# Layered sequence model: gated recurrences, attention, convolution mixers and modulated feed-forward blocks

A Trainium2 kernel in raw Bass, and a series of changes to it. Each change is traced through the code, then its result is given.

Each engine runs its own instruction queue, and explicit semaphores order the queues. Weight units pass through a ring of `RING = 3` slots: ScalarE makes the high part `whi`, VectorE or GpSimd makes the remainder `wlo`, and in `job` TensorE sums three products of the split operands into the PSUM bank `L[0]` or `L[1]`. In the hg loop eight passes of a chunked gated recurrence run across ScalarE, VectorE and TensorE, with buffers alternating by pass parity. TensorE interleaves 24 `ada_h` units into these passes: from the second unit on, `modulate` first calls `turn`, which waits on `ada_out` until ScalarE has copied the previous unit's row. On ScalarE, `upto` makes the units up to v and, just before each one, calls `rows_out()` for the unit `RING` places earlier if that is the next ada unit.

## The inputs

The reference program's inputs, by name, type and shape:

~~~text
x: float32 [1, 256, 1024]
mem: float32 [1, 256, 1024]
norm_mix_g: float32 [2, 1024]
norm_ffn_g: float32 [2, 1024]
a_w_in: float32 [1, 1024, 3336]
a_gate_b: float32 [1, 8]
a_conv_w: float32 [1, 4, 1536]
a_conv_b: float32 [1, 1536]
a_head_g: float32 [1, 768]
a_w_out: float32 [1, 1024, 1024]
kv_norm_g: float32 [1024]
w_kv: float32 [1024, 1536]
b_w_in: float32 [1, 1024, 1024]
b_rel_bias: float32 [1, 12, 192]
b_w_out: float32 [1, 1024, 1024]
mem_w_kv: float32 [2, 1024, 512]
ffn_w_up: float32 [2, 1024, 5632]
ffn_conv_w: float32 [2, 3, 2816]
ffn_conv_b: float32 [2, 2816]
ffn_w_down: float32 [2, 2816, 1024]
final_g: float32 [1024]
c_2: float32 [1, 1024]
ctx_2: float32 [1, 256, 1024]
c_ctx_2: float32 [1024]
ada_w_2: float32 [2, 1024, 6144]
ada_b_2: float32 [2, 6144]
norm_mix_w_2: float32 [2, 1024]
norm_ffn_w_2: float32 [2, 1024]
ev_w_in_2: float32 [1, 1024, 4096]
ev_w_out_2: float32 [1, 1024, 1024]
na_rpb_2: float32 [1, 8, 15, 31]
hg_lb_logits_2: float32 [2, 2, 512]
hg_norm_w_2: float32 [1, 512]
od_w_in_2: float32 [1, 1024, 3072]
od_conv_w_2: float32 [1, 3, 1024]
od_conv_b_2: float32 [1, 1024]
od_w_out_2: float32 [1, 1024, 1024]
ffn_w_up_2: float32 [2, 1024, 5632]
ffn_conv_w_2: float32 [2, 3, 2816]
ffn_conv_b_2: float32 [2, 2816]
ffn_w_down_2: float32 [2, 2816, 1024]
final_norm_w_2: float32 [1024]
~~~

## The kernel

This version passes the check below. Parts that the changes do not touch are left out, as marked.

~~~python
import concourse.bass as bass
from concourse import mybir
from contextlib import ExitStack
FP = mybir.dt.float32
FR = mybir.dt.float32r
U32 = mybir.dt.uint32
ACT = mybir.ActivationFunctionType
ALU = mybir.AluOpType
AXX = mybir.AxisListType.X
P = 128
D = 1024
KB = D // P
T = 256
EPS = 1e-6
FF = 2816
NI = FF // 256
RING = 3
NEG = -1e30
MH, MD = 4, 192
BH = 12
HGH = 4
CH = 32
NCH = T // CH
STREAM = [
# ... lines 25 to 35 left out
class Job:
    def __init__(self, unit, kind, half, src, number, banked):
        self.unit, self.kind, self.half, self.src = unit, kind, half, src
        self.number, self.banked = number, banked
# ... lines 40 to 60 left out
JOBS, NU, LAST, ADA = plan()
MODS = [(n, j) for n in ADA for j in JOBS[n]]
ADA_UNITS = {j.unit for _, j in MODS}
VECS = {}
# ... lines 65 to 70 left out
NVEC = _at
CONS = {}
# ... lines 73 to 76 left out
NCON = _at
HCONS = {"m_f": (0, T), "m_b": (T, T), "scan_f": (512, 512), "scan_b": (1024, 512)}
def build(nc, io, out):
    JN = JOBS
    with ExitStack() as ctx:
        def sb(name, shape, dt=FP):
            return ctx.enter_context(nc.sbuf_tensor(name, shape, dt))
        def sem(name):
            return ctx.enter_context(nc.semaphore(name))
# ... lines 86 to 180 left out
        def vc(name, c=0, n=1):
            at = VECS[name][0] + c
            return vec[:, at:at + n]
        def cn(name):
            if name in HCONS:
                return idle(*HCONS[name])
            at, w = CONS[name]
            return con[:, at:at + w]
        def psum(name):
            return ctx.enter_context(nc.psum_tensor(name, [P, 512], FP))
        L = [psum("L0"), psum("L1")]
# ... lines 192 to 208 left out
        T_A = memory_tiles(0, qm)
        T_B = [tile(h, qb, bq, lambda p, c, w: bk[p, c, 0:w], P * (qb + 1),
# ... lines 211 to 213 left out
        T_N = [tile(h, qb, nq, lambda p, c, w: nk[p, c, 0:w], 512,
# ... lines 215 to 217 left out
        SB_, PT_, OB = [Dn[0], Dn[1], L[1]], [Dn[2], Dn[3]], [N0, L[0]]
# ... lines 219 to 222 left out
        out_done = sem("out_done")
        dve_step, act_step = sem("dve_step"), sem("act_step")
        R = {n: sem(n) for n in (
            "ones_set", "cc_ready", "sc_hi", "sc_lo", "ada_out", "ada_turned", "ctx_hi", "ctx_lo", "sq_done", "ss_done", "rv_done", "rs_done", "t_done",
            "h_hi_done", "h_lo_done", "x_ready", "mod_ready", "q_silu", "o_sig",
            "gate_tm", "gate_sum", "gate_T", "gate_in", "gate_e", "gate_l", "row_ready", "em_exp", "em_ready",
            "acol_T", "acol_ready", "ml_s", "ml_arg", "ml_e", "ml_mask", "ml_p", "ml_num", "ml_sq", "ml_ss",
            "ml_post", "ml_rv", "ml_rs", "ml_h", "mix_hi_done", "mix_lo_done", "ffn_act", "hdh_done", "hdl_done", "down_done",
            "at_sc", "at_max", "at_exp", "at_nrm", "at_tp", "at_pt", "at_o", "bias_ready", "hgf_sig", "hgq_silu",
            "lb_in", "lb_exp", "hg_fg", "hg_g", "hg_b", "hg_bd", "hg_e", "hg_kd", "hg_att", "hg_kdt",
            "hg_am", "hg_u", "hg_st", "hg_o", "hg_sq", "hg_ss", "hg_rv", "hg_rs", "hg_h", "od_h")}
        MIX = {"ml": 2, "memA": 4, "B": 12, "hg": 16, "na": 20, "od": 24}
        N_FINAL = 11
        def pieces(h):
            b = 3 * (h // 2)
            return (b, b + 1, 0) if h % 2 == 0 else (b + 2, b + 1, 64)
        def evacuated(name):
            j = JOBS[name][0]
            return j.banked
        def finished(name):
            return JOBS[name][-1].number + 1
        block = ctx.enter_context(nc.Block())
        @block.sync
# ... lines 246 to 262 left out
        def _(gp):
# ... lines 264 to 293 left out
            for j in JOBS["ada_h"]:
                lo(j)
            gp.wait_ge(R["mix_lo_done"], MIX["hg"])
            for half in range(2):
                for h in range(8):
# ... lines 299 to 302 left out
        def _(act):
            A = nc.scalar
# ... lines 305 to 310 left out
            def rows_out():
# ... lines 312 to 318 left out
                copied[0] += 1
            def upto(v):
                while made[0] <= min(v, NU - 1):
                    if copied[0] < len(MODS) and made[0] - RING == MODS[copied[0]][1].unit:
                        rows_out()
                    hi(made[0])
                    made[0] += 1
            def jobs(name, after=None):
                for n, j in enumerate(JOBS[name]):
                    upto(j.unit + 2)
                    if after:
                        act.wait_ge(job_evac, j.banked + 1)
                        after(n, j)
            def square(src, i):
# ... lines 333 to 338 left out
            def stat(src, ready):
                for i in range(4):
                    act.wait_ge(*ready(i))
                    square(src, i)
                root()
# ... lines 344 to 355 left out
            def ffn_parts(n):
                return lambda i: (R["x_ready"], 4 * n + i + 1)
            def attention(tl, t0, g0, ahead=False):
                n = len(tl)
                for i in range(n + 5):
                    if i < n:
                        a, g = tl[i], t0 + i
                        act.wait_ge(R["at_max"], g + 1)
                        if g >= 3:
                            act.wait_ge(R["at_tp"], g - 2)
                        A.activation(a["p"][g % 3][:, 0:a["w"]], SB_[g % 3][:, 0:a["w"]], ACT.Exp,
                                     bias=small[g % 3][:, 0:1], accum_out=small[g % 3][:, 1:2]) \
                            .then_inc(R["at_exp"], 1)
                    if 0 <= i - 2 < n:
                        a, g = tl[i - 2], t0 + i - 2
                        act.wait_ge(R["at_tp"], g + 1)
                        if g >= 2:
                            act.wait_ge(R["at_o"], g - 1)
                        A.activation(a["t"][g % 2][:, 0:a["w"]], PT_[g % 2][:, 0:a["w"]], ACT.Copy) \
                            .then_inc(R["at_pt"], 1)
                    if i >= 4 and (i - 4) % 4 == 3:
                        gg = (i - 4) // 4
                        act.wait_ge(R["at_o"], t0 + i - 3)
                        A.activation(mix_hi[:, tl[i - 4]["mix"], :], OB[(g0 + gg) % 2][:, 0:T], ACT.Copy) \
                            .then_inc(R["mix_hi_done"], 1)
                    if ahead and i < n and i % 2:
                        rows_out()
                        upto(made[0])
            def ffn(name, f, func):
                j0, u0, b0 = JOBS[name][0].number, JOBS[name][0].unit, JOBS[name][0].banked
                def wh(r, i):
                    s = (u0 + r) % RING
                    act.wait_ge(raw_full[s], i * 16 + 16 * ((u0 + r) // RING + 1))
                    act.wait_ge(job_done, i * 3 + (j0 + r - RING + 1))
                    A.activation(whi[s][:], raw[s][:], ACT.Copy).then_inc(unit_hi, 1)
                def gate(i):
                    act.wait_ge(job_evac, i * 2 + (b0 + 1))
                    A.activation(f_s, f_y, func).then_inc(R["ffn_act"], 1)
                def hidden(i, down):
                    act.wait_ge(job_evac, i * 2 + (b0 + 2))
                    if down is not None:
                        act.wait_ge(job_done, down)
                    A.activation(hd_hi[:], f_h, ACT.Copy).then_inc(R["hdh_done"], 1)
                upto(u0 + 2)
                gate(0)
                upto(u0 + 3)
                hidden(0, None)
                upto(u0 + 4)
                gate(1)
                upto(u0 + 5)
                upto(u0 + 6)
                hidden(1, j0 + 5)
                with act.Fori(2, NI - 1) as i:
                    wh(1, i)
                    gate(i)
                    wh(2, i)
                    wh(3, i)
                    hidden(i, i * 3 + (j0 + 2))
                made[0] = u0 + 3 * (NI - 1) + 1
                i = NI - 1
                upto(u0 + 3 * i + 1)
                gate(i)
                upto(u0 + 3 * i + 2)
                upto(u0 + 3 * i + 3)
                hidden(i, i * 3 + (j0 + 2))
# ... lines 421 to 515 left out
            jobs("e_hq", hq_silu(hq))
            jobs("e_hg", hq_silu(hg))
            act.wait_ge(R["lb_in"], 1)
            A.activation(lb[:, 0:2], lb[:, 0:2], ACT.Exp).then_inc(R["lb_exp"], 1)
            ada0 = JOBS["ada_h"][0].unit
            for e in range(2 * HGH + 2):
                s = e % 2
                if e < 2 * HGH:
                    act.wait_ge(R["hg_fg"], e + 1)
                    A.activation(s_b[s], s_fg[s], ACT.Ln).then_inc(R["hg_g"], 1)
                if 0 < e <= 2 * HGH:
                    act.wait_ge(R["hg_att"], e)
                    A.activation(s_kt.rearrange("p a b -> p (a b)"), Dn[1][:], ACT.Copy).then_inc(R["hg_kdt"], 1)
                if 0 < e <= 2 * HGH:
                    upto(ada0 + 3 * e)
                if e < 2 * HGH:
                    act.wait_ge(R["hg_b"], e + 1)
                    if e > 1:
                        act.wait_ge(R["hg_o"], e - 1)
                    A.activation(s_q[s], s_b[s][:, 0:T], ACT.Exp).then_inc(R["hg_e"], 1)
                    A.activation(s_k[s], s_b[s][:, 0:T], ACT.Exp, scale=-1.0).then_inc(R["hg_e"], 1)
                    ends = s_b[s][:, CH - 1:T:CH] if s == 0 else s_b[s][:, 0:T:CH]
                    A.activation(s_dec[s][:], ends, ACT.Exp).then_inc(R["hg_e"], 1)
                    act.wait_ge(R["hg_bd"], e + 1)
                    A.activation(s_bd[s], s_bd[s], ACT.Exp).then_inc(R["hg_e"], 1)
                if 0 < e <= 2 * HGH:
                    upto(ada0 + 3 * e + 1)
                if e >= 2 and e % 2 == 0:
                    h = e // 2 - 1
                    act.wait_ge(R["hg_o"], e)
                    A.activation(hf[0][:, h, 0:T], L[h % 2][:, 0:T], ACT.Square).then_inc(R["hg_sq"], 1)
                if e >= 3 and e % 2 == 1:
                    h = (e - 3) // 2
                    act.wait_ge(R["hg_rv"], h + 1)
                    A.activation(rs[:], var[:], ACT.Sqrt).then_inc(R["hg_rs"], 1)
                    act.wait_ge(R["hg_h"], h + 1)
                    A.activation(mix_hi[:, 4 + h, :], hf[0][:, h, T:512], ACT.Copy).then_inc(R["mix_hi_done"], 1)
                if e < 2 * HGH:
                    upto(ada0 + 3 * e + 2)
            rows_out()
            jobs("e_nq")
            jobs("e_nk")
            jobs("e_nv")
            attention(T_N, len(T_A) + len(T_B), 10)
            jobs("e_out", lambda n, j: square(x, n))
            root()
            apply(lambda k: mod[:, 0, 24 + k, 0:1])
            ffn("ffn2", 2, ACT.Gelu)
            stat(x, ffn_parts(2))
# ... lines 565 to 571 left out
            jobs("o_cu", o_round)
            jobs("o_out", lambda n, j: square(x, n))
            root()
            apply(lambda k: mod[:, 1, 24 + k, 0:1])
# ... lines 576 to 578 left out
        def _(dve):
            V = nc.vector
            steps, made, stats, applied, rounded = [0], [0], [0], [0], [0]
            def step(ins):
                ins.then_inc(dve_step, 1)
                steps[0] = steps[0] + 1
            def sync():
                dve.wait_ge(dve_step, steps[0])
            def lo(v):
                dve.wait_ge(unit_hi, v + 1)
                V.tensor_tensor(wlo[v % RING][:], raw[v % RING][:], whi[v % RING][:].bitcast(FP), ALU.subtract) \
                    .then_inc(unit_lo, 1)
            def upto(v):
                while made[0] <= min(v, NU - 1) and made[0] not in ADA_UNITS:
                    lo(made[0])
                    made[0] += 1
            def past_ada(name):
                assert made[0] == JOBS[name][0].unit
                made[0] = JOBS[name][-1].unit + 1
                dve.wait_ge(unit_lo, made[0])
                upto(made[0] + 1)
            def bank(j):
                return L[j.banked % 2]
            def jobs(name, evac, after={}):
                for n, j in enumerate(JOBS[name]):
                    upto(j.unit + 2)
                    dve.wait_ge(job_done, j.number + 1)
                    evac(n, j, bank(j)).then_inc(job_evac, 1)
                    if n in after:
                        after[n]()
            def pair(ap):
                return ap.rearrange("p (a b) -> p a b", b=T)
            def stat(dim=D):
                dve.wait_ge(R["ss_done"], stats[0] + 1)
                stats[0] += 1
                step(V.tensor_scalar(var[:], N0[:, 0:T], 1.0 / dim, EPS, ALU.mult, ALU.add))
                sync()
                V.reciprocal(var[:], var[:]).then_inc(R["rv_done"], 1)
# ... lines 617 to 651 left out
            def attention(tl, t0, g0, mixbase, ada=None):
                n = len(tl)
                for i in range(n + 4):
                    if i < n:
                        a, g = tl[i], t0 + i
                        dve.wait_ge(R["at_sc"], g + 1)
                        V.tensor_reduce(small[g % 3][:, 0:1], SB_[g % 3][:, 0:a["w"]], AXX, ALU.max, negate=True) \
                            .then_inc(R["at_max"], 1)
                    if 0 <= i - 1 < n:
                        a, g = tl[i - 1], t0 + i - 1
                        dve.wait_ge(R["at_exp"], g + 1)
                        step(V.reciprocal(small[g % 3][:, 2:3], small[g % 3][:, 1:2]))
                        sync()
                        p = a["p"][g % 3][:, 0:a["w"]]
                        V.tensor_scalar(p, p, small[g % 3][:, 2:3], None, ALU.mult).then_inc(R["at_nrm"], 1)
                    if i >= 4 and (i - 4) % 4 == 3:
                        gg = (i - 4) // 4
                        m = tl[i - 4]["mix"]
                        dve.wait_ge(R["mix_hi_done"], mixbase + gg + 1)
                        V.tensor_tensor(mix_lo[:, m, :], OB[(g0 + gg) % 2][:, 0:T], mix_hi[:, m, :].bitcast(FP),
                                        ALU.subtract).then_inc(R["mix_lo_done"], 1)
                    if ada and i == n:
                        past_ada(ada)
            def residual(name, gate=None):
                def evac(n, j, b):
                    if gate is None:
                        dst = x[:, 2 * n:2 * n + 2, :]
                        return V.tensor_tensor(dst, dst, pair(b[:]), ALU.add)
                    d = [x[:, 2 * n + c, :] for c in range(2)]
                    step(V.scalar_tensor_tensor(d[0], b[:, 0:T], gate(2 * n), d[0], ALU.mult, ALU.add))
                    return V.scalar_tensor_tensor(d[1], b[:, T:512], gate(2 * n + 1), d[1], ALU.mult, ALU.add)
                jobs(name, evac)
# ... lines 684 to 783 left out
            def gate_rows():
                dve.wait_ge(R["gate_T"], 1)
                step(V.tensor_copy(g_row[0:4, 0:2, :], N0[0:4, :].rearrange("p (a b) -> p a b", b=T)))
                sync()
                V.scalar_tensor_tensor(g4[2], g4[1], -1.0, g4[1], ALU.mult, ALU.min).then_inc(R["gate_in"], 1)
                step(V.tensor_scalar(g4[1], g4[1], 0.0, None, ALU.min))
            def gate_scans():
# ... lines 791 to 803 left out
            def gate_columns():
# ... lines 805 to 809 left out
                sync()
                V.tensor_scalar(g4[5], g4[5], 1e18, None, ALU.min).then_inc(R["em_ready"], 1)
            jobs("a_qk", qk_conv, {1: gate_bias, 5: gate_rows})
            jobs("a_v", lambda n, j, b: V.tensor_copy(av[:, :, 256 * n:256 * n + 256], pair(b[:])), {0: gate_scans})
# ... lines 814 to 865 left out
            for i in range(2):
# ... lines 867 to 869 left out
                V.tensor_tensor(mix_lo[:, b3, :], m_hm[:, b3, :], mix_hi[:, b3, :].bitcast(FP), ALU.subtract) \
                    .then_inc(R["mix_lo_done"], 1)
            attention(T_A, 0, 0, MIX["ml"], "ada_a")
            residual("a_out")
# ... lines 874 to 912 left out
            for d, name in ((0, "e_ff"), (1, "e_fb")):
                jobs(name, lambda n, j, b, d=d: V.tensor_copy(hf[d][:, n, :], b[:]))
            jobs("e_hi", lambda n, j, b: V.tensor_copy(hv[:, 2 * (n % 2):2 * (n % 2) + 2, 256 * (n // 2):256 * (n // 2) + 256],
                                                       pair(b[:])))
            jobs("e_hq", lambda n, j, b: V.tensor_copy(hq[:, 2 * n:2 * n + 2, :], pair(b[:])))
            jobs("e_hg", lambda n, j, b: V.tensor_copy(hg[:, 2 * n:2 * n + 2, :], pair(b[:])))
            lg = vc("hg_lb", 0, 16).rearrange("p (l d h) -> p l d h", l=2, d=2)
            step(V.tensor_tensor(lb[:, 2], lg[:, 0], lg[:, 1], ALU.max))
            sync()
            step(V.tensor_tensor(lb[:, 0], lg[:, 0], lb[:, 2], ALU.subtract))
            V.tensor_tensor(lb[:, 1], lg[:, 1], lb[:, 2], ALU.subtract).then_inc(R["lb_in"], 1)
            dve.wait_ge(R["lb_exp"], 1)
            step(V.tensor_tensor(lb[:, 3], lb[:, 0], lb[:, 1], ALU.add))
            sync()
# ... lines 927 to 933 left out
            sync()
            dve.wait_ge(ld["hcons"], 16)
            dve.wait_ge(R["hgf_sig"], 2 * HGH)
            dve.wait_ge(R["hgq_silu"], 4)
            chunk_mask = [cn("m_f"), cn("m_b")]
            resets = [cn("scan_f"), cn("scan_b")]
            def values(h):
                for tb in range(2):
                    for c in range(4):
                        step(V.tensor_scalar(s_vb[:, tb, c * P:c * P + P], hv[:, tb, h * P:h * P + P],
                                             cn("row4")[:, c:c + 1], None, ALU.mult))
            def forget(e):
                h, d = e // 2, e % 2
                V.tensor_scalar(s_fg[d], hf[d][:, h, :], lb[:, 3, d, h:h + 1], lb[:, 2, d, h:h + 1],
                                ALU.mult, ALU.add).then_inc(R["hg_fg"], 1)
            def mask(e):
                dve.wait_ge(R["hg_att"], e + 1)
                if e >= 2:
                    dve.wait_ge(R["hg_o"], e - 1)
                V.copy_predicated(s_am[e % 2], chunk_mask[e % 2].bitcast(U32), Dn[0][:, 0:T]) \
                    .then_inc(R["hg_am"], 1)
            def decays(e):
                d = e % 2
                dve.wait_ge(R["hg_g"], e + 1)
                order = (lambda ap: ap[:, ::-1]) if d else (lambda ap: ap)
                V.tensor_tensor_scan(order(s_b[d]), order(resets[d]), order(s_b[d]), 0.0, ALU.mult, ALU.add) \
                    .then_inc(R["hg_b"], 1)
                step(V.tensor_scalar(s_fg[d], s_fg[d], -1.0, 1.0, ALU.mult, ALU.add))
                dve.wait_ge(R["hg_b"], e + 1)
                c3 = s_b[d][:, 0:T].rearrange("p (c n) -> p c n", n=CH)
                end = c3[:, :, 0:1] if d else c3[:, :, CH - 1:CH]
                cend = s_b[d][:, T:T + 1] if d else s_b[d][:, 511:512]
                step(V.tensor_tensor(s_bd[d][:, 0:T].rearrange("p (c n) -> p c n", n=CH),
                                     end.to_broadcast([P, NCH, CH]), c3, ALU.subtract))
                V.tensor_tensor(s_bd[d][:, T:512], cend.to_broadcast([P, T]), s_b[d][:, T:512], ALU.subtract) \
                    .then_inc(R["hg_bd"], 1)
            def states(e):
                chunks = list(range(NCH))[::-1] if e % 2 else list(range(NCH))
                dve.wait_ge(R["hg_u"], e + 1)
                if e:
# ... lines 974 to 976 left out
                for a, b in zip(chunks[:-1], chunks[1:]):
                    ins = V.scalar_tensor_tensor(s_st[:, b, :], s_st[:, a, :], s_dec[e % 2][:, a:a + 1],
                                                 Dn[2 + a // 4][:, (a % 4) * P:(a % 4) * P + P], ALU.mult, ALU.add)
                    if b == chunks[-1]:
                        ins.then_inc(R["hg_st"], 1)
                    else:
                        step(ins)
                        sync()
            def decayed(e):
                h, d = e // 2, e % 2
                dve.wait_ge(R["hg_e"], 4 * e + 4)
                sync()
                step(V.tensor_tensor(s_q[d], s_q[d], hq[:, h, :], ALU.mult))
                step(V.tensor_tensor(s_k[d], s_k[d], s_fg[d][:, 0:T], ALU.mult))
                V.tensor_tensor(s_bd[d], s_bd[d], s_fg[d], ALU.mult).then_inc(R["hg_kd"], 1)
            values(0)
            passes = 2 * HGH
            for i in range(passes + 3):
                if i < passes:
                    forget(i)
                if i >= 4 and i % 2 == 0:
                    h = i // 2 - 2
                    dve.wait_ge(R["hg_rs"], h + 1)
                    step(V.scalar_tensor_tensor(hf[1][:, h, 0:T], L[h % 2][:, 0:T], vc("hg_w", h), rs[:],
                                                ALU.mult, ALU.mult))
                    sync()
                    V.tensor_tensor(hf[0][:, h, T:512], hf[1][:, h, 0:T], hg[:, h, :], ALU.mult) \
                        .then_inc(R["hg_h"], 1)
                if 0 < i <= passes:
                    mask(i - 1)
                if i < passes:
                    decays(i)
                if i >= 4 and i % 2 == 0:
                    dve.wait_ge(R["mix_hi_done"], MIX["B"] + h + 1)
                    V.tensor_tensor(mix_lo[:, 4 + h, :], hf[0][:, h, T:512], mix_hi[:, 4 + h, :].bitcast(FP),
                                    ALU.subtract).then_inc(R["mix_lo_done"], 1)
                if i >= 3 and i % 2:
                    h = (i - 3) // 2
                    dve.wait_ge(R["hg_ss"], h + 1)
                    step(V.tensor_scalar(var[:], N0[:, 0:T], 1.0 / P, EPS, ALU.mult, ALU.add))
                    sync()
                    V.reciprocal(var[:], var[:]).then_inc(R["hg_rv"], 1)
                if 0 < i <= passes:
                    states(i - 1)
                if i and i % 2 == 0 and i < passes:
                    values(i // 2)
                if i < passes:
                    decayed(i)
            past_ada("ada_h")
            modulation(1, [(3, 8, 0, "mix_w2", KB), (4, 32, 0, "ffn_w2", KB)])
            jobs("e_nq", lambda n, j, b: V.tensor_scalar(nq[:, 2 * n:2 * n + 2, :], pair(b[:]), 0.125, None, ALU.mult))
            jobs("e_nk", lambda n, j, b: V.tensor_copy(nk[:, n, :], b[:]))
            jobs("e_nv", lambda n, j, b: V.tensor_copy(nv[:, 2 * (n % 2):2 * (n % 2) + 2, 256 * (n // 2):256 * (n // 2) + 256],
                                                       pair(b[:])))
            dve.wait_ge(ld["nbias"], 16 * 16)
            V.tensor_tensor(nbias, nbias, cn("na").unsqueeze(1).to_broadcast([P, 48, 64]), ALU.add) \
                .then_inc(R["bias_ready"], 1)
            attention(T_N, len(T_A) + len(T_B), 10, MIX["hg"])
            residual("e_out", lambda k: mod[:, 0, 16 + k, 0:1])
            stat()
            apply(lambda k: gain[:, 2, k:k + 1], shift=lambda k: mod[:, 0, 24 + k, 0:1])
# ... lines 1038 to 1045 left out
            def short_conv(n):
                dve.wait_ge(job_evac, JOBS["o_cu"][2 * n + 1].banked + 1)
                at = VECS["od_conv"][0] + 8 * n
                if n:
                    dve.wait_ge(R["mix_lo_done"], MIX["na"] + n)
                step(conv(ocv, ocu, [(lambda c, o=o: vec[:, at + 4 * c + o:at + 4 * c + o + 1]) for o in range(3)],
                          lambda c: vec[:, at + 4 * c + 3:at + 4 * c + 4], CENTRED3))
                sync()
                V.tensor_tensor(ocv, ocv, ogb[:, 2 * n:2 * n + 2, :], ALU.mult).then_inc(R["od_h"], 1)
                dve.wait_ge(R["mix_hi_done"], MIX["na"] + n + 1)
                V.tensor_tensor(mix_lo[:, 2 * n:2 * n + 2, :], ocv, mix_hi[:, 2 * n:2 * n + 2, :].bitcast(FP),
                                ALU.subtract).then_inc(R["mix_lo_done"], 1)
            for n, j in enumerate(JOBS["o_cu"]):
                upto(j.unit + 2)
                dve.wait_ge(job_done, j.number + 1)
                c_or_u(n, j, bank(j)).then_inc(job_evac, 1)
                dve.wait_ge(job_evac, j.banked + 1)
                if n % 2:
                    short_conv(n // 2)
            residual("o_out", lambda k: mod[:, 1, 16 + k, 0:1])
            stat()
            apply(lambda k: gain[:, 4, k:k + 1], shift=lambda k: mod[:, 1, 24 + k, 0:1])
            ffn("ffn3", 3, CENTRED3, lambda k: mod[:, 1, 40 + k, 0:1])
            stat()
            apply(lambda k: vc("fin_w2", k), to_h=False)
        @block.tensor
        def _(pe):
            mm = nc.tensor.matmul
            stats, h_in = [0], [0]
            def mm3(dst, w, h, start, stop):
                for n, (a, b) in enumerate(((0, 0), (0, 1), (1, 0))):
                    ins = mm(dst, w[a], h[b], start=start and n == 0, stop=stop and n == 2, skip_group_check=True)
                return ins
            def job(j, first=False, h_base=None):
                s = j.unit % RING
                w = [r[s][:].rearrange("p (k n) -> p k n", n=256) for r in (whi, wlo)]
                rows = (mix_hi, mix_lo) if j.src == "mix" else (h_hi, h_lo)
                c0, cw = {"lat": (0, T), "mix": (0, T), "ctx": (T, T), "both": (0, 512)}[j.src]
                pe.wait_ge(unit_lo, j.unit + 1)
                if j.banked >= 2:
                    pe.wait_ge(job_evac, j.banked - 1)
                b = L[j.banked % 2]
                for part in range(1 if j.kind == "fm2" else 2):
                    for k in range(KB):
                        if first and part == 0 and h_base is not None:
                            pe.wait_ge(R["h_lo_done"], h_base + k + 1)
                        if j.kind in ("fm", "ffn"):
                            dst = b[:, part * T:part * T + T]
                            W = [q[:, k, part * P:part * P + P] for q in w]
                            H = [q[:, k, c0:c0 + cw] for q in rows]
                        elif j.kind == "fm2":
                            dst = b[:]
                            W = [q[:, k, j.half * P:j.half * P + P] for q in w]
                            H = [q[:, k, :] for q in rows]
                        else:
                            dst = b[:, part * 256:part * 256 + 256]
                            at = (c0 if j.kind == "tm" else j.half * T) + part * P
                            W = [q[:, k, at:at + P] for q in rows]
                            H = [q[:, k, :] for q in w]
                        ins = mm3(dst, W, H, k == 0, k == KB - 1)
                ins.then_inc(job_done, 1)
            def jobs(name, fresh=False, after={}):
                for n, j in enumerate(JOBS[name]):
                    job(j, n == 0, h_in[0] if fresh else None)
                    if n == 0 and fresh:
                        h_in[0] += KB
                    if n in after:
                        after[n]()
            def turn(n):
                pe.wait_ge(R["ada_out"], 2 * n + 2)
                name = MODS[n][0]
                for c in range(2):
                    ins = mm(m_cols[:, 2 * n + c, :], ada_row[name][c], cn("fold")[0:4], start=True,
                             stop=True)
                ins.then_inc(R["ada_turned"], 1)
            def modulate(name, u):
                v, n = JOBS[name][u].unit, ADA[name] + u
                if u:
                    turn(n - 1)
                pe.wait_ge(unit_lo, v + 1)
                for k in range(KB):
                    for q in (whi, wlo):
                        ins = mm(m_rows, sc_hl[:, k, :], q[v % RING][:, k * 256:k * 256 + 256],
                                 start=k == 0 and q is whi, stop=k == KB - 1 and q is wlo)
                ins.then_inc(job_done, 1)
            def sums(i):
                pe.wait_ge(R["sq_done"], 4 * stats[0] + i + 1)
                for k in (2 * i, 2 * i + 1):
                    ins = mm(N0[:, 0:T], ones[:, 0:P], sq[:, k, :], start=k == 0, stop=k == KB - 1)
                if i == 3:
                    ins.then_inc(R["ss_done"], 1)
                    stats[0] += 1
            def stat():
                for i in range(4):
                    sums(i)
            def residual(name):
                jobs(name, after={1: lambda: sums(0), 2: lambda: sums(1)})
                sums(2)
                sums(3)
            def attention(tl, t0, g0, mixbase, ada=None):
                n = len(tl)
                for i in range(n + 3):
                    if i < n:
                        a, g = tl[i], t0 + i
                        if g >= 3:
                            pe.wait_ge(R["at_exp"], g - 2)
                        b = SB_[g % 3]
                        ins = mm(b[:, 0:a["w"]], a["q"], a["k"], start=True, stop=a["bias"] is None)
                        if a["bias"] is not None:
                            ins = mm(b[:, 0:a["nb"]], cn("flip"), a["bias"], start=False, stop=True)
                        ins.then_inc(R["at_sc"], 1)
                    if 0 <= i - 2 < n:
                        a, g = tl[i - 2], t0 + i - 2
                        pe.wait_ge(R["at_nrm"], g + 1)
                        if g >= 2:
                            pe.wait_ge(R["at_pt"], g - 1)
                        for kb in range(a["w"] // P):
                            ins = nc.tensor.transpose(PT_[g % 2][:, kb * P:kb * P + P],
                                                      a["p"][g % 3][:, kb * P:kb * P + P], ident)
                        ins.then_inc(R["at_tp"], 1)
                    if i >= 3:
                        a, g = tl[i - 3], t0 + i - 3
                        gg = (i - 3) // 4
                        pe.wait_ge(R["at_pt"], g + 1)
                        if (i - 3) % 4 == 0 and gg >= 2:
                            pe.wait_ge(R["mix_lo_done"], mixbase + gg - 1)
                        pr, c = a["pr"], a["qb"] * P
                        dst = OB[(g0 + gg) % 2][pr:pr + 64, c:c + P]
                        for kb, v in enumerate(a["v"]):
                            ins = mm(dst, v, a["t"][g % 2][:, kb * P:kb * P + P], start=kb == 0,
                                     stop=kb == len(a["v"]) - 1)
                        ins.then_inc(R["at_o"], 1)
                    if ada and i < n and i % 2 == 0:
                        modulate(ada, i // 2)
                if ada:
                    turn(23)
            def ffn(name, f):
                jl = JOBS[name]
                j0, u0, b0 = jl[0].number, jl[0].unit, jl[0].banked
                def chunk(r, i, which):
                    s = (u0 + r) % RING
                    pe.wait_ge(unit_lo, i * 3 + (u0 + r + 1))
                    pe.wait_ge(job_evac, i * 2 + (b0 + which - 1))
                    b = L[(b0 + which) % 2]
                    w = [q[s][:].rearrange("p (k n) -> p k n", n=256) for q in (whi, wlo)]
                    for part in range(2):
                        for k in range(KB):
                            ins = mm3(b[:, part * T:part * T + T], [q[:, k, part * P:part * P + P] for q in w],
                                      [q[:, k, 0:T] for q in (h_hi, h_lo)], k == 0, k == KB - 1)
                    ins.then_inc(job_done, 1)
                def down(r, i, first=False):
                    s = (u0 + r) % RING
                    pe.wait_ge(unit_lo, i * 3 + (u0 + r + 1))
                    pe.wait_ge(R["hdl_done"], i + f * NI)
                    w = [q[s][:].rearrange("p (k n) -> p k n", n=D) for q in (whi, wlo)]
                    for kt in range(2):
                        for c in range(KB):
                            ins = mm3(Dn[c // 2][:, (c % 2) * T:(c % 2) * T + T],
                                      [q[:, kt, c * P:c * P + P] for q in w],
                                      [q[:, kt, :] for q in (hd_hi, hd_lo)],
                                      first and kt == 0 and c % 2 == 0, False)
                    ins.then_inc(job_done, 1)
                def last_down():
                    s = (u0 + 3 * NI - 1) % RING
                    pe.wait_ge(unit_lo, u0 + 3 * NI)
                    pe.wait_ge(R["hdl_done"], NI * (f + 1))
                    w = [q[s][:].rearrange("p (k n) -> p k n", n=D) for q in (whi, wlo)]
                    for c in range(KB):
                        for kt in range(2):
                            ins = mm3(Dn[c // 2][:, (c % 2) * T:(c % 2) * T + T],
                                      [q[:, kt, c * P:c * P + P] for q in w],
                                      [q[:, kt, :] for q in (hd_hi, hd_lo)], False, kt == 1)
                        if c % 2 and c < KB - 1:
                            ins.then_inc(R["down_done"], 1)
                    ins.then_inc(job_done, 1)
                job(jl[0], True, h_in[0])
                h_in[0] += KB
                for j in jl[1:4]:
                    job(j)
                down(1, 1, first=True)
                with pe.Fori(2, NI - 1) as i:
                    chunk(-1, i, 0)
                    chunk(0, i, 1)
                    down(1, i)
                i = NI - 1
                chunk(-1, i, 0)
                chunk(0, i, 1)
                down(1, i)
                last_down()
                stat()
# ... lines 1236 to 1278 left out
            def weighted(dst, lhs):
                mm(dst, lhs(0), m_p[:, 0:T], start=True, stop=False)
                return mm(dst[:, P:T], lhs(1), m_p[:, T:T + P], start=False, stop=True)
            pe.wait_ge(R["em_ready"], 1)
            pe.wait_ge(R["q_silu"], 6)
            pe.wait_ge(R["sc_lo"], 1)
            scores(0)
            for h in range(MH):
# ... lines 1287 to 1296 left out
                pe.wait_ge(R["ml_sq"], 2 * h + 2)
                mm(N0[:, 0:T], ones[:, 0:P], m_sq[:, 0, :], start=True, stop=False)
                mm(N0[:, 0:T], ones[hp, 0:P], m_sq[hp, 1, :], start=False, stop=True).then_inc(R["ml_ss"], 1)
                modulate("ada_a", 2 * h)
                modulate("ada_a", 2 * h + 1)
            turn(7)
            pe.wait_ge(R["mix_lo_done"], MIX["ml"])
            pe.wait_ge(job_evac, evacuated("a_out"))
            attention(T_A, 0, 0, MIX["ml"])
            pe.wait_ge(R["mix_lo_done"], MIX["memA"])
            residual("a_out")
            ffn("ffn0", 0)
            jobs("kv_k", fresh=True)
            jobs("kv_v")
            jobs("b_q", fresh=True)
            jobs("b_qm")
            pe.wait_ge(job_evac, evacuated("b_out"))
            pe.wait_ge(R["bias_ready"], 2)
            attention(T_B, len(T_A), 2, MIX["memA"], "ada_b")
            pe.wait_ge(R["mix_lo_done"], MIX["B"])
            residual("b_out")
            ffn("ffn1", 1)
            stat()
            stat()
            h_in[0] += KB
            pe.wait_ge(R["mod_ready"], 1)
            jobs("e_ff", fresh=True)
            jobs("e_fb")
            jobs("e_hi")
            jobs("e_hq")
# ... lines 1327 to 1331 left out
            for e in range(2 * HGH):
                h, d = e // 2, e % 2
                pe.wait_ge(R["hg_kd"], e + 1)
                for tb in range(2):
                    mm(Dn[0][:, tb * P:tb * P + P], s_k[d][:, tb * P:tb * P + P], s_q[d][:, tb * P:tb * P + P],
                       start=True, stop=True)
                for b in range(4):
                    ins = nc.tensor.transpose(Dn[1][:, b * P:b * P + P], s_bd[d][:, b * P:b * P + P], ident)
                ins.then_inc(R["hg_att"], 1)
                modulate("ada_h", 3 * e)
                if d == 0 and h:
                    head_sums(h - 1)
                pe.wait_ge(R["hg_kdt"], e + 1)
                for tb in range(2):
                    mm(Dn[1][:, 0:P], s_kt[:, 2 + tb, :], hv[:, 2 + tb, h * P:h * P + P], start=tb == 0,
                       stop=tb == 1)
                for tb in range(2):
                    ins = mm(Dn[2 + tb][:], s_kt[:, tb, :], s_vb[:, tb, :], start=True, stop=True)
                ins.then_inc(R["hg_u"], 1)
                modulate("ada_h", 3 * e + 1)
                pe.wait_ge(R["hg_am"], e + 1)
                pe.wait_ge(R["hg_st"], e + 1)
                if d == 0 and h >= 2:
                    pe.wait_ge(R["hg_h"], h - 1)
                for tb in range(2):
                    mm(L[h % 2][:, tb * P:tb * P + P], hv[:, tb, h * P:h * P + P], s_am[d][:, tb * P:tb * P + P],
                       start=d == 0 and tb == 0, stop=False, skip_group_check=True)
                for c in range(NCH):
                    ins = mm(L[h % 2][:, c * CH:c * CH + CH], s_st[:, c, :], s_q[d][:, c * CH:c * CH + CH],
                             start=False, stop=d == 1 and c == NCH - 1, skip_group_check=True)
                ins.then_inc(R["hg_o"], 1)
                modulate("ada_h", 3 * e + 2)
            head_sums(HGH - 1)
            turn(47)
            pe.wait_ge(R["mix_lo_done"], MIX["hg"])
            jobs("e_nq")
            jobs("e_nk")
            jobs("e_nv")
            pe.wait_ge(job_evac, evacuated("e_out"))
            pe.wait_ge(R["bias_ready"], 3)
            attention(T_N, len(T_A) + len(T_B), 10, MIX["hg"])
            pe.wait_ge(R["mix_lo_done"], MIX["na"])
            residual("e_out")
            ffn("ffn2", 2)
            jobs("o_b", fresh=True)
            jobs("o_cu")
            pe.wait_ge(R["mix_lo_done"], MIX["od"])
            residual("o_out")
            ffn("ffn3", 3)
def kernel(**inputs):
    import numpy as np
    import concourse.bacc as bacc
    from concourse.bass_utils import run_bass_kernel_spmd as run
    a = {k: np.asarray(v) for k, v in inputs.items()}
    def rows(m):
        return np.ascontiguousarray(m.T.reshape(KB, P, -1).transpose(1, 0, 2))
    def cols(v):
        v = v.reshape(v.shape[:-1] + (-1, P))
        return np.moveaxis(v, -1, 0)
    def units(w):
        n = w.shape[1] // 256
        return w.reshape(KB, P, n, 256).transpose(2, 1, 0, 3).reshape(n, P, 2048)
    def ffn_units(first, second, down):
        g, u = units(first), units(second)
        d = down.reshape(NI, 2, P, D).transpose(0, 2, 1, 3).reshape(NI, P, 2048)
        out = [g[0], u[0]]
# ... lines 1398 to 1419 left out
    CAUSAL, CENTRED = (2, 1, 0), (1, 0, 2)
# ... lines 1421 to 1447 left out
    consts = {
        "ident": np.eye(P, dtype=f32), "flip": np.eye(P, dtype=f32)[::-1], "causal": (q <= k).astype(f32),
        "m_f": np.tile((same & (q <= k)).astype(f32), (1, 2)), "m_b": np.tile((same & (q >= k)).astype(f32), (1, 2)),
# ... lines 1451 to 1465 left out
    for n in arrays:
        arrays[n] = np.ascontiguousarray(arrays[n])
        io[n] = nc.dram_tensor(f"in_{n}", arrays[n].shape, FP, kind="ExternalInput").ap()
    out = nc.dram_tensor("out_0", (P, KB, T), FP, kind="ExternalOutput").ap()
# ... lines 1470 to 1474 left out
~~~

## The check

Each version is built for the chip and then run in the instruction-level simulator with its race detector on. The run must end, and the outputs must be finite and agree with the reference within bounds. A version can fail by a data race (a PSUM bank conflict among them), a semaphore race, a deadlock, NaN or inf, wrong values, a read of memory that it has not written, or a refusal by the build. The simulator fills memory that was never written with NaN and refuses most reads of bytes that still belong to an earlier tile.

## Change 1, to the kernel above

This one passes the check and is taken as given; a later change starts from it.

~~~diff
--- before.py
+++ after.py
@@ -229,7 +229,7 @@
             "acol_T", "acol_ready", "ml_s", "ml_arg", "ml_e", "ml_mask", "ml_p", "ml_num", "ml_sq", "ml_ss",
             "ml_post", "ml_rv", "ml_rs", "ml_h", "mix_hi_done", "mix_lo_done", "ffn_act", "hdh_done", "hdl_done", "down_done",
             "at_sc", "at_max", "at_exp", "at_nrm", "at_tp", "at_pt", "at_o", "bias_ready", "hgf_sig", "hgq_silu",
-            "lb_in", "lb_exp", "hg_fg", "hg_g", "hg_b", "hg_bd", "hg_e", "hg_kd", "hg_att", "hg_kdt",
+            "lb_in", "lb_exp", "hg_fg", "hg_g", "hg_b", "hg_bd", "hg_e", "hg_kd", "hg_vb", "hg_att", "hg_kdt",
             "hg_am", "hg_u", "hg_st", "hg_o", "hg_sq", "hg_ss", "hg_rv", "hg_rs", "hg_h", "od_h")}
         MIX = {"ml": 2, "memA": 4, "B": 12, "hg": 16, "na": 20, "od": 24}
         N_FINAL = 11
@@ -527,7 +527,7 @@
                     act.wait_ge(R["hg_att"], e)
                     A.activation(s_kt.rearrange("p a b -> p (a b)"), Dn[1][:], ACT.Copy).then_inc(R["hg_kdt"], 1)
                 if 0 < e <= 2 * HGH:
-                    upto(ada0 + 3 * e)
+                    upto(ada0 + 3 * e - 1)
                 if e < 2 * HGH:
                     act.wait_ge(R["hg_b"], e + 1)
                     if e > 1:
@@ -539,6 +539,7 @@
                     act.wait_ge(R["hg_bd"], e + 1)
                     A.activation(s_bd[s], s_bd[s], ACT.Exp).then_inc(R["hg_e"], 1)
                 if 0 < e <= 2 * HGH:
+                    upto(ada0 + 3 * e)
                     upto(ada0 + 3 * e + 1)
                 if e >= 2 and e % 2 == 0:
                     h = e // 2 - 1
@@ -550,8 +551,6 @@
                     A.activation(rs[:], var[:], ACT.Sqrt).then_inc(R["hg_rs"], 1)
                     act.wait_ge(R["hg_h"], h + 1)
                     A.activation(mix_hi[:, 4 + h, :], hf[0][:, h, T:512], ACT.Copy).then_inc(R["mix_hi_done"], 1)
-                if e < 2 * HGH:
-                    upto(ada0 + 3 * e + 2)
             rows_out()
             jobs("e_nq")
             jobs("e_nk")
@@ -940,8 +939,8 @@
             def values(h):
                 for tb in range(2):
                     for c in range(4):
-                        step(V.tensor_scalar(s_vb[:, tb, c * P:c * P + P], hv[:, tb, h * P:h * P + P],
-                                             cn("row4")[:, c:c + 1], None, ALU.mult))
+                        V.tensor_scalar(s_vb[:, tb, c * P:c * P + P], hv[:, tb, h * P:h * P + P],
+                                        cn("row4")[:, c:c + 1], None, ALU.mult).then_inc(R["hg_vb"], 1)
             def forget(e):
                 h, d = e // 2, e % 2
                 V.tensor_scalar(s_fg[d], hf[d][:, h, :], lb[:, 3, d, h:h + 1], lb[:, 2, d, h:h + 1],
@@ -1076,7 +1075,7 @@
                 for n, (a, b) in enumerate(((0, 0), (0, 1), (1, 0))):
                     ins = mm(dst, w[a], h[b], start=start and n == 0, stop=stop and n == 2, skip_group_check=True)
                 return ins
-            def job(j, first=False, h_base=None):
+            def job(j, first=False, h_base=None, mixed=None):
                 s = j.unit % RING
                 w = [r[s][:].rearrange("p (k n) -> p k n", n=256) for r in (whi, wlo)]
                 rows = (mix_hi, mix_lo) if j.src == "mix" else (h_hi, h_lo)
@@ -1089,6 +1088,8 @@
                     for k in range(KB):
                         if first and part == 0 and h_base is not None:
                             pe.wait_ge(R["h_lo_done"], h_base + k + 1)
+                        if first and part == 0 and mixed is not None:
+                            pe.wait_ge(R["mix_lo_done"], mixed(k))
                         if j.kind in ("fm", "ffn"):
                             dst = b[:, part * T:part * T + T]
                             W = [q[:, k, part * P:part * P + P] for q in w]
@@ -1104,9 +1105,9 @@
                             H = [q[:, k, :] for q in w]
                         ins = mm3(dst, W, H, k == 0, k == KB - 1)
                 ins.then_inc(job_done, 1)
-            def jobs(name, fresh=False, after={}):
+            def jobs(name, fresh=False, after={}, mixed=None):
                 for n, j in enumerate(JOBS[name]):
-                    job(j, n == 0, h_in[0] if fresh else None)
+                    job(j, n == 0, h_in[0] if fresh else None, mixed)
                     if n == 0 and fresh:
                         h_in[0] += KB
                     if n in after:
@@ -1138,8 +1139,10 @@
             def stat():
                 for i in range(4):
                     sums(i)
-            def residual(name):
-                jobs(name, after={1: lambda: sums(0), 2: lambda: sums(1)})
+            def residual(name, mixed):
+                if JOBS[name][0].banked % 2 == 0 and name != "o_out":
+                    pe.wait_ge(R["mix_lo_done"], mixed(KB - 1))
+                jobs(name, after={1: lambda: sums(0), 2: lambda: sums(1)}, mixed=mixed)
                 sums(2)
                 sums(3)
             def attention(tl, t0, g0, mixbase, ada=None):
@@ -1303,8 +1306,7 @@
             pe.wait_ge(R["mix_lo_done"], MIX["ml"])
             pe.wait_ge(job_evac, evacuated("a_out"))
             attention(T_A, 0, 0, MIX["ml"])
-            pe.wait_ge(R["mix_lo_done"], MIX["memA"])
-            residual("a_out")
+            residual("a_out", lambda k: MIX["ml"] + max(k - 5, 0))
             ffn("ffn0", 0)
             jobs("kv_k", fresh=True)
             jobs("kv_v")
@@ -1313,8 +1315,7 @@
             pe.wait_ge(job_evac, evacuated("b_out"))
             pe.wait_ge(R["bias_ready"], 2)
             attention(T_B, len(T_A), 2, MIX["memA"], "ada_b")
-            pe.wait_ge(R["mix_lo_done"], MIX["B"])
-            residual("b_out")
+            residual("b_out", lambda k: MIX["memA"] + k + 1)
             ffn("ffn1", 1)
             stat()
             stat()
@@ -1342,6 +1343,8 @@
                 if d == 0 and h:
                     head_sums(h - 1)
                 pe.wait_ge(R["hg_kdt"], e + 1)
+                if d == 0:
+                    pe.wait_ge(R["hg_vb"], 8 * h + 8)
                 for tb in range(2):
                     mm(Dn[1][:, 0:P], s_kt[:, 2 + tb, :], hv[:, 2 + tb, h * P:h * P + P], start=tb == 0,
                        stop=tb == 1)
@@ -1370,13 +1373,11 @@
             pe.wait_ge(job_evac, evacuated("e_out"))
             pe.wait_ge(R["bias_ready"], 3)
             attention(T_N, len(T_A) + len(T_B), 10, MIX["hg"])
-            pe.wait_ge(R["mix_lo_done"], MIX["na"])
-            residual("e_out")
+            residual("e_out", lambda k: MIX["hg"] + min(k + 1, 4))
             ffn("ffn2", 2)
             jobs("o_b", fresh=True)
             jobs("o_cu")
-            pe.wait_ge(R["mix_lo_done"], MIX["od"])
-            residual("o_out")
+            residual("o_out", lambda k: MIX["na"] + k // 2 + 1)
             ffn("ffn3", 3)
 def kernel(**inputs):
     import numpy as np
~~~

## Change 2, on top of change 1

~~~diff
--- before.py
+++ after.py
@@ -527,7 +527,7 @@
                     act.wait_ge(R["hg_att"], e)
                     A.activation(s_kt.rearrange("p a b -> p (a b)"), Dn[1][:], ACT.Copy).then_inc(R["hg_kdt"], 1)
                 if 0 < e <= 2 * HGH:
-                    upto(ada0 + 3 * e - 1)
+                    upto(ada0 + 3 * e)
                 if e < 2 * HGH:
                     act.wait_ge(R["hg_b"], e + 1)
                     if e > 1:
@@ -539,7 +539,6 @@
                     act.wait_ge(R["hg_bd"], e + 1)
                     A.activation(s_bd[s], s_bd[s], ACT.Exp).then_inc(R["hg_e"], 1)
                 if 0 < e <= 2 * HGH:
-                    upto(ada0 + 3 * e)
                     upto(ada0 + 3 * e + 1)
                 if e >= 2 and e % 2 == 0:
                     h = e // 2 - 1
@@ -1001,10 +1000,10 @@
                     sync()
                     V.tensor_tensor(hf[0][:, h, T:512], hf[1][:, h, 0:T], hg[:, h, :], ALU.mult) \
                         .then_inc(R["hg_h"], 1)
+                if i < passes:
+                    decays(i)
                 if 0 < i <= passes:
                     mask(i - 1)
-                if i < passes:
-                    decays(i)
                 if i >= 4 and i % 2 == 0:
                     dve.wait_ge(R["mix_hi_done"], MIX["B"] + h + 1)
                     V.tensor_tensor(mix_lo[:, 4 + h, :], hf[0][:, h, T:512], mix_hi[:, 4 + h, :].bitcast(FP),
@@ -1017,10 +1016,10 @@
                     V.reciprocal(var[:], var[:]).then_inc(R["hg_rv"], 1)
                 if 0 < i <= passes:
                     states(i - 1)
+                if i < passes:
+                    decayed(i)
                 if i and i % 2 == 0 and i < passes:
                     values(i // 2)
-                if i < passes:
-                    decayed(i)
             past_ada("ada_h")
             modulation(1, [(3, 8, 0, "mix_w2", KB), (4, 32, 0, "ffn_w2", KB)])
             jobs("e_nq", lambda n, j, b: V.tensor_scalar(nq[:, 2 * n:2 * n + 2, :], pair(b[:]), 0.125, None, ALU.mult))
~~~

It moves upto(ada0 + 3 * e) back ahead of ScalarE's exponentials and, on VectorE, puts decays before mask and decayed before values. Two things are to be checked: whether decays(i) overwrites s_b, s_fg and s_bd only after their earlier readers finish, without mask(i - 1)'s wait on hg_att, and whether s_vb is rewritten after its last reader and read only after its hg_vb count.

`decays(i)` rewrites `s_b[d]`, `s_fg[d]` and `s_bd[d]` with d = i % 2, last used in pass i - 2. It waits for `hg_g` i + 1, so ScalarE's `Ln` has read `s_fg`. `decayed(i - 2)` waited for `hg_e` 4i - 4, so the exponentials over `s_b` and `s_bd` are finished. TensorE's transposes of that `s_bd` end in `hg_att` i - 1, which `mask(i - 2)` awaited one iteration earlier; `mask(i - 1)` concerns the other parity. `Ln` needs only `forget(i)` and ScalarE's pass i - 1, and `hg_h` still precedes `decays(i)`, so no circle forms.

`values(h)` runs at i = 2h, after `states(2h - 1)` waited for `hg_u` 2h, which follows the last `s_vb` read of head h - 1. Its 8 increments bring `hg_vb` to 8h + 8, TensorE's wait before pass 2h reads; pass 2h + 1 comes later on that queue. `decayed` reads no `s_vb`.

The earlier `upto(ada0 + 3 * e)` copies the rows of units 3e - 4 (from e = 2 on) and 3e - 3. TensorE runs unit 3e - 4 at the end of pass e - 2, and unit 3e - 3 right after `hg_att` e, which ScalarE has already awaited; the `turn` of unit 3e - 3 needs only row 3e - 4, which ScalarE copies first.

Verdict: it passes the check.

Result: the version passed the check.

## Change 3, to the kernel above

~~~diff
--- before.py
+++ after.py
@@ -538,8 +538,8 @@
                     A.activation(s_dec[s][:], ends, ACT.Exp).then_inc(R["hg_e"], 1)
                     act.wait_ge(R["hg_bd"], e + 1)
                     A.activation(s_bd[s], s_bd[s], ACT.Exp).then_inc(R["hg_e"], 1)
-                if 0 < e <= 2 * HGH:
-                    upto(ada0 + 3 * e + 1)
+                    if e:
+                        upto(ada0 + 3 * e + 1)
                 if e >= 2 and e % 2 == 0:
                     h = e // 2 - 1
                     act.wait_ge(R["hg_o"], e)
~~~

It moves ScalarE's upto(ada0 + 3 * e + 1) under the e < 2 * HGH condition, so the call no longer runs at e equal to 2 * HGH. Two things are to be checked: whether made and copied stay in step through the final rows_out() and jobs("e_nq"), and whether every row that turn needs before head_sums(HGH - 1) is copied before ScalarE waits on R["hg_rv"] at e equal to 2 * HGH + 1.

After pass 8's `upto(ada0 + 3 * e)`, `made[0]` is ada0 + 25, and the last row copied is that of `ada_h` unit 21. As `turn(47)` closes unit 23, that is row 45, so `copied[0]` is 46. The final `rows_out()` would copy unit 22, and `upto` inside `jobs("e_nq")` would copy unit 23 before making ada0 + 26. In program order the two counters come back into step.

TensorE's pass 7 increments `hg_o` to 8 and then runs `modulate("ada_h", 3 * e + 2)`, unit 23. Its `turn(46)` waits for `2 * n + 2` = 94 on `ada_out`, but 46 rows give 92. `head_sums(HGH - 1)` stands behind that wait.

ScalarE passes `hg_o` 8, squares, and in pass 9 waits for `hg_rv` 4. VectorE produces that at i = 9 only after `hg_ss` 4, which belongs to the sums of head 3 in `head_sums(HGH - 1)`. So TensorE waits for ScalarE's row 46, ScalarE for VectorE's `hg_rv`, and VectorE for TensorE's `hg_ss`. The missing `rows_out()` is queued after ScalarE's wait, and the three engines deadlock.

Verdict: it deadlocks.

Result: the version deadlocked.

~~~text
DeadlockException: Deadlock detected!
simulate(): machine quiescent with 47 timeline(s) still parked — deadlock:
  core 0 I-12675: parked on SemWait { wait: SyncWait { sync_type: semaphore, id: 113, ant_name: Some("unit_lo"), wait_mode: sem_ge_reg, wait_value: None, wait_reg: Some("SP_tmp_62") }, receive_overhead_ns: 0 }
  core 0 I-1580: parked on SemWait { wait: SyncWait { sync_type: semaphore, id: 193, ant_name: Some("hg_rv"), wait_mode: sem_ge_imm, wait_value: Some(4), wait_reg: None }, receive_overhead_ns: 8 }
  core 0 I-1582: parked on DeviceAcquire { device: Engine { engine: Activation, component: WAIT_STAGE }, role: OTHER, parts: DeviceParts { mask: 65535, mode: 0 } }
  core 0 I-1584: parked on DeviceAcquire { device: Engine { engine: Activation, component: WAIT_STAGE }, role: OTHER, parts: DeviceParts { mask: 65535, mode: 0 } }
[cut]
~~~

## Change 4, to the kernel above

~~~diff
--- before.py
+++ after.py
@@ -527,7 +527,7 @@
                     act.wait_ge(R["hg_att"], e)
                     A.activation(s_kt.rearrange("p a b -> p (a b)"), Dn[1][:], ACT.Copy).then_inc(R["hg_kdt"], 1)
                 if 0 < e <= 2 * HGH:
-                    upto(ada0 + 3 * e)
+                    upto(ada0 + 3 * e - 1)
                 if e < 2 * HGH:
                     act.wait_ge(R["hg_b"], e + 1)
                     if e > 1:
@@ -539,6 +539,7 @@
                     act.wait_ge(R["hg_bd"], e + 1)
                     A.activation(s_bd[s], s_bd[s], ACT.Exp).then_inc(R["hg_e"], 1)
                 if 0 < e <= 2 * HGH:
+                    upto(ada0 + 3 * e)
                     upto(ada0 + 3 * e + 1)
                 if e >= 2 and e % 2 == 0:
                     h = e // 2 - 1
~~~

It puts upto(ada0 + 3 * e - 1) in the earlier place in ScalarE's hg loop and moves upto(ada0 + 3 * e) after the exponentials. Two things are to be checked: whether ScalarE's waits on hg_b, hg_o and hg_bd can complete before rows_out releases TensorE's next turn, and whether every ada_h unit is still made, with its row copied, in the order modulate consumes them.

In pass e ScalarE now waits for `hg_b` e + 1, `hg_o` e - 1 and `hg_bd` e + 1 before it copies the row of unit 3e - 3. TensorE's pass e - 1 needs that row at `modulate` of unit 3e - 2, after `hg_u` e. `hg_b` and `hg_bd` come from `decays(e)`, which VectorE runs after `mask(e - 1)`; that mask needs `hg_att` e and `hg_o` e - 2. TensorE raises `hg_att` e at the head of pass e - 1, and `hg_o` e - 1 belongs to pass e - 2. `states(e - 1)` follows `decays(e)`. None of the three waits needs the held row, and the wait for `hg_o` e on even passes still stands after the copy.

Pass e - 1 ends with `upto(ada0 + 3 * e + 2)` for its own e, so `made[0]` is ada0 + 3e and `upto(ada0 + 3 * e - 1)` makes nothing. The later calls make units 3e, 3e + 1 and 3e + 2, with rows 3e - 3, 3e - 2 and 3e - 1 copied first. Pass 8 copies rows 21 and 22, and the last `rows_out()` copies 23: 24 rows, ascending, as `modulate` takes them.

Verdict: it passes the check.

Result: the version passed the check.
